# A change to a kernel

A Trainium2 kernel in raw Bass. Each change is traced through the code before it is run; then its result is given, and at the end why.

## The inputs

From the reference program:

~~~python
D_MODEL = 1024
BATCH = 1
SEQ = 1024
DEPTH = 1
CHUNK = 64
POOL_WIDTH = 512
POOL_WINDOWS = (2, 4, 8, 16)
POOL_GROUPS = len(POOL_WINDOWS)
POOL_GROUP_DIM = POOL_WIDTH // POOL_GROUPS
HEAD_DIM = 64
N_Q_HEADS = 8
N_KV_HEADS = 2
GQA_GROUP = N_Q_HEADS // N_KV_HEADS
WINDOW = 128
WINDOW_CHUNKS = WINDOW // CHUNK
ROPE_THETA = 500000.0
ROT_DIM = HEAD_DIM // 4
Q_WIDTH = N_Q_HEADS * HEAD_DIM
KV_WIDTH = N_KV_HEADS * HEAD_DIM
IN_WIDTH = POOL_WIDTH + Q_WIDTH + 2 * KV_WIDTH + 2 * D_MODEL
SPLITS = (POOL_WIDTH,
          POOL_WIDTH + Q_WIDTH,
          POOL_WIDTH + Q_WIDTH + KV_WIDTH,
          POOL_WIDTH + Q_WIDTH + 2 * KV_WIDTH,
          POOL_WIDTH + Q_WIDTH + 2 * KV_WIDTH + D_MODEL)
PEER_HEADS = 8
PEER_QDIM = 256
PEER_HALF = PEER_QDIM // 2
N_KEYS = 128
N_EXPERTS = N_KEYS * N_KEYS
PEER_TOPK = 16
PEER_BLOCK = 128
EPS = 1e-6
kernel_name = "chunk_causal_pool_swa_peer_hybrid"
_drawn_inputs = setup_inputs
def setup_inputs(seed: int = 0) -> dict:
    key = jax.random.key(seed)
    ks = jax.random.split(key, 17)
    f32 = jnp.float32
    n = lambda k, shape: jax.random.normal(k, shape, f32)
    return {
        "x": n(ks[0], (BATCH, SEQ, D_MODEL)),
        "g_mix": 1.0 + 0.02 * n(ks[1], (DEPTH, D_MODEL)),
        "w_in": n(ks[2], (DEPTH, D_MODEL, IN_WIDTH)) * D_MODEL ** -0.5,
        "w_pool_grp": n(ks[3], (DEPTH, POOL_GROUPS, POOL_GROUP_DIM, POOL_GROUP_DIM)) * POOL_GROUP_DIM ** -0.5,
        "pool_scale": 1.0 + 0.02 * n(ks[4], (DEPTH, POOL_WIDTH)),
        "attn_sinks": 0.5 * n(ks[5], (DEPTH, N_Q_HEADS)),
        "w_branch_pool": n(ks[6], (DEPTH, POOL_WIDTH, D_MODEL)) * POOL_WIDTH ** -0.5,
        "w_branch_attn": n(ks[7], (DEPTH, Q_WIDTH, D_MODEL)) * Q_WIDTH ** -0.5,
        "w_out": n(ks[8], (DEPTH, D_MODEL, D_MODEL)) * D_MODEL ** -0.5,
        "g_ffn": 1.0 + 0.02 * n(ks[9], (DEPTH, D_MODEL)),
        "w_peer_q": n(ks[10], (DEPTH, D_MODEL, PEER_HEADS * PEER_QDIM)) * D_MODEL ** -0.5,
        "peer_keys_1": n(ks[11], (DEPTH, N_KEYS, PEER_HALF)) * PEER_HALF ** -0.5,
        "peer_keys_2": n(ks[12], (DEPTH, N_KEYS, PEER_HALF)) * PEER_HALF ** -0.5,
        "expert_down": n(ks[13], (DEPTH, N_EXPERTS, D_MODEL)) * D_MODEL ** -0.5,
        "expert_up": n(ks[14], (DEPTH, N_EXPERTS, D_MODEL)) * PEER_HEADS ** -0.5,
        "g_final": 1.0 + 0.02 * n(ks[15], (D_MODEL,)),
    }
def setup_inputs(seed=0):
    import zlib
    import numpy as np
    out = dict(_drawn_inputs(seed))
    spreads = {}
    factors = {'g_mix': 2.83, 'pool_scale': 9.47, 'attn_sinks': 64.0, 'g_final': 23.536, 'g_ffn': 22.391}
    for name, (base, spread) in spreads.items():
        noise = np.random.default_rng([zlib.crc32(name.encode()), seed]).standard_normal(out[name].shape)
        drawn = base * np.exp(spread * noise) if base else spread * noise
        out[name] = __import__('jax').numpy.asarray(drawn.astype(out[name].dtype))
    for name, factor in factors.items():
        out[name] = (out[name] * factor).astype(out[name].dtype)
    return out
~~~

## The kernel

This version passes the check below. Parts that the changes do not touch are left out, as marked.

~~~python
from contextlib import ExitStack
import concourse.bass as bass
from concourse import mybir
import numpy as np
P = 128
D = 1024
KD = D // P
T = 1024
TG = 512
NG = T // TG
TT = TG // P
NBLK = T // P
# ... lines 13 to 17 left out
CH = 64
PH = 8
NK = 128
NPAIR = NK // 2
TOPK = 16
NSEL = PH * TOPK
# ... lines 24 to 26 left out
DT = ND * P
# ... lines 28 to 30 left out
HALF_ROW = TOPK // 2
NCAND = TOPK + (HALF_ROW - 1) * HALF_ROW + HALF_ROW
NEG_BIG = -3.4028234e38
NBANK = 8
# ... lines 35 to 37 left out
U32 = mybir.dt.uint32
# ... lines 39 to 42 left out
TILES = ([("p", j) for j in range(NPOOL)] + [("k",), ("v",)] + [("q", j) for j in range(4)]
         + [("gp", 0), ("ga", 0), ("gp", 1), ("ga", 1), ("b", 0), ("b", 1)]
         + [(n, m) for m in range(2, KD) for n in ("gp", "ga", "b")]
         + [("out", k) for k in range(KD)] + [("pq", n) for n in range(2 * PH)])
# ... lines 47 to 53 left out
V_GMIX, V_GFFN, V_PSCALE = 0, KD, 2 * KD
V_SINK = V_PSCALE + NPOOL
NVEC = V_SINK + NH
R_COS, R_SIN, R_CNT = 0, TG, 2 * TG
NROPE = R_CNT + NPOOL * PAD
# ... lines 59 to 64 stand in the diff
FIRST_LATE = min(LATE.values())
LOOKUPS = {1: (4, 0), 2: (4, 1), 3: (5, 0), 4: (5, 1), 5: (6, 0), 6: (6, 1), 7: (7, 0)}
def mixer_jobs():
    jobs = [("xT", k) for k in range(KD)]
    jobs += [("p", j) for j in range(NPOOL)] + [("k",), ("v",), ("rot", 0)]
# ... lines 70 to 85 left out
    jobs += [("xo", t, n) for t in range(TT) for n in range(2)]
    jobs += [("xT2", k) for k in range(KD)]
    jobs += [("pq", 0)]
    for n in range(2 * PH):
        if n + 1 < 2 * PH:
            jobs += [("pq", n + 1)]
# ... lines 92 to 97 stand in the diff
ROOTS[1, 0] = ((0, 1, 2, 3),)
SCALES = {norm: ("dve", "dve", "act", "both") for norm in NORMS}
SCALES[0, 0] = ("dve", "pool", "act", "dve")
SCALES[1, 0] = ("act", "act", "act", "act")
def roots_until(g, n, t):
    before = sum(len(ROOTS[norm]) for norm in NORMS[:NORMS.index((g, n))])
    return before + [t in of for of in ROOTS[g, n]].index(True) + 1
def scales_until(engine, g, n, t):
    of = [who for norm in NORMS[:NORMS.index((g, n))] for who in SCALES[norm]] + list(SCALES[g, n][:t + 1])
# ... lines 107 to 113 stand in the diff
        taken = [0]
        def place(name, shape, dt=F32, at=None):
            size = 4
            for n in shape[1:]:
                size *= n
            if at is None:
                at = taken[0]
                taken[0] += (size + 31) // 32 * 32
            return nc.alloc_sbuf_tensor_at(f"m_{name}", shape, dt, offset=room + at)
        def here():
            return taken[0]
        def sem(name):
            return ctx.enter_context(nc.semaphore(name))
        banks = [ctx.enter_context(nc.psum_tensor(f"bank{i}", [P, 512], F32)) for i in range(NBANK)]
# ... lines 128 to 169 left out
        pre = place("pre", [P, 2, DT], F32, at_q)
# ... lines 171 to 178 left out
        taken[0] = at_prT + 8192
# ... lines 180 to 185 left out
        sg = place("sg", [P, 2, 2, TG])
        smask = place("smask", [P, 4, NK])
        small = place("small", [P, 88])
        vtop = place("vtop", [P, TT, 2, TOPK])
        itop = place("itop", [P, 2, TT, TOPK], U32)
# ... lines 191 to 199 stand in the diff
        assert room + taken[0] <= nc.sbuf_usable_end, room + taken[0] - nc.sbuf_usable_end
        s12 = [place(f"s12_{i}", [P, 2, 2, TT, P], F32, at) for i, at in enumerate((at_pooled, at_yaT, at_sg, at_prT))]
        hits = [place(f"hits{i}", [P, TT * TOPK, TOPK], F32, at) for i, at in enumerate((at_sums, at_pr))]
        vlate = [place(f"vlate{i}", [P, TT, 2, TOPK], F32, at_gffn + 512 * i) for i in range(4)]
# ... lines 204 to 212 stand in the diff
        tile_in = [sem(f"tile_in{i}") for i in range(RING)]
        w_high, w_low = sem("m_w_high"), sem("m_w_low")
        out_used = sem("out_used")
        job_full = sem("job_full")
        ssq_ready = sem("ssq_ready")
# ... lines 218 to 229 left out
        m_ready = sem("m_ready")
        exp_ready = sem("exp_ready")
# ... lines 232 to 234 left out
        pr_ready = sem("pr_ready")
# ... lines 236 to 249 left out
        hit_ready = sem("hit_ready")
# ... lines 251 to 255 left out
        pre_done, pre_kept = sem("pre_done"), sem("pre_kept")
# ... lines 257 to 259 left out
        dve_own = sem("dve_own")
# ... lines 261 to 263 left out
        frees = {}
        for k in range(KD):
            frees["xT", k] = (hT_low, k + 1, 2 * KD)
            frees["xT2", k] = (hT_low, KD + k + 1, 2 * KD)
        for j in range(NPOOL):
            frees["p", j] = (p_ready, j + 1, NPOOL)
            frees["grp", j] = (yp_low, j + 1, NPOOL)
            frees["q", j] = (raw_ready, j + 2, 5)
        frees["k",] = (raw_ready, 1, 5)
        frees["v",] = (vT_kept, 1, 1)
        for c in range(2):
            frees["vT", c] = (v_ready, c + 1, 2)
        for i in range(5):
            frees["rot", i] = (roped, i + 1, 5)
        for t in range(TT):
            for kv in range(2):
                frees["sc", t, kv] = (exp_ready, 9 * t + 4 * kv + 5, 9 * TT)
                frees["pT", t, kv] = (prT_ready, 2 * t + kv + 1, 2 * TT)
            frees["pv", t] = (yaT_low, t + 1, TT)
            for n in range(2):
                frees["xo", t, n] = (x2_ready, 2 * t + n + 1, 2 * TT)
        for m in range(KD):
            for i, name in enumerate(("gp", "ga")):
                frees[name, m] = (sig_ready, 2 * m + 1 + i, 2 * KD) if m > 1 else (early_kept, 2 * m + 1 + i, TT)
            frees["bp", m] = frees["ba", m] = (merged, m + 1, KD)
# ... lines 289 to 297 stand in the diff
            return junk[t][:] if (g, n) == (1, 0) else h[:, t]
        def wait_scaled(eng, g, n, t):
            for engine, done in h_by.items():
                count = scales_until(engine, g, n, t)
                if SCALES[g, n][t] in (engine, "both") and count:
                    eng.wait_ge(done, count)
# ... lines 304 to 310 left out
        def wait_job(eng, g, *job):
            eng.wait_ge(job_full, (g + 1) * NJ + JOBS[job] + 1)
        def wait_used(eng, n):
            g, i = divmod(n, NTILE)
            tile = TILES[i]
            if g == NG:
                eng.wait_ge(pre_done, i + 1)
            elif tile[0] == "out" and tile[1] < KD - 1:
                eng.wait_ge(out_used, g * (KD - 1) + tile[1] + 1)
            else:
                wait_job(eng, g, *{"b": ("ba", tile[-1]), "out": ("xo", TT - 1, 1)}.get(tile[0], tile))
        block = ctx.enter_context(nc.Block())
        @block.sync
        def _(sp):
# ... lines 325 to 327 left out
            def load_tile(n):
# ... lines 329 to 331 left out
                src = io["tiles"][i] if g < NG else io["downT"][2 * PRE[i // 2] + i % 2]
# ... lines 333 to 342 left out
            for g in range(NG):
                for i in range(NTILE):
# ... lines 345 to 348 left out
                    if i == TILE["pq", 3] and g == 0:
# ... lines 350 to 354 left out
                    if i == TILE["pq", 6] and g + 1 == NG:
# ... lines 356 to 364 left out
                    if i == TILE["pq", 4] and g + 1 < NG:
# ... lines 366 to 373 left out
            for i in range(NPRE):
                if NG * NTILE + RING + i < LAST:
                    load_tile(NG * NTILE + RING + i)
                sp.wait_ge(pre_kept, i + 1)
                sp.dma_start(scr["pre"][i], pre[:, i % 2]).then_inc(pre_out[i % 2], 16)
# ... lines 379 to 382 left out
            for i in range(2):
                sp.wait_ge(pre_out[i], 8 * NPRE)
        @block.tensor
        def _(pe):
            pe.sem_inc(job_full, NJ)
# ... lines 388 to 398 stand in the diff
                    return whi[:, n % RING], wlo[:, n % RING]
                def term(out, a, b, c, d, first, last):
                    nc.tensor.matmul(out, a, c, start=first, stop=False)
                    nc.tensor.matmul(out, a, d, start=False, stop=False)
                    return nc.tensor.matmul(out, b, c, start=False, stop=last)
                def project(job, tile, half=None):
                    out = by_tile(begin(*job)[:])
                    w_hi, w_lo = weights(*tile)
                    for k in range(KD):
                        if half is not None:
# ... lines 409 to 411 left out
                    ins.then_inc(job_full, 1)
                def branch(job, w, hi, lo, first):
                    out = begin(*job)[:]
# ... lines 415 to 417 left out
                    ins.then_inc(job_full, 1)
                def turn(job, src):
                    out = begin(*job)
                    for i, a in enumerate(src):
                        ins = nc.tensor.transpose(out[:, i * P:(i + 1) * P], a, ident)
                    ins.then_inc(job_full, 1)
                def turn_normed(name, n):
                    for t, ks in [(t, ks) for ks in (range(KD - 2), range(KD - 2, KD)) for t in range(TT - 1)] + [(TT - 1, range(KD))]:
                        wait_scaled(pe, g, n, t)
                        for k in ks:
                            out = begin(name, k) if t == 0 else bank(name, k)
                            ins = nc.tensor.transpose(out[:, t * P:(t + 1) * P], scaled_place(g, n, t)[:, k * P:(k + 1) * P], ident)
                            if t == TT - 1:
                                ins.then_inc(job_full, 1)
                turn_normed("xT", 0)
# ... lines 433 to 437 left out
                def partner(i):
                    out = begin("rot", i)
                    pe.wait_ge(raw_ready, g * 5 + i + 1)
                    nc.tensor.matmul(out[:], const[:, C_PERM:C_PERM + P], zr[:, i % 2],
                                     start=True, stop=True).then_inc(job_full, 1)
# ... lines 443 to 452 left out
                def scores(t):
# ... lines 454 to 465 left out
                    for j in range(4):
                        for kv in range(2):
# ... lines 468 to 472 left out
                            if j == 3:
                                ins.then_inc(job_full, 1)
# ... lines 475 to 478 left out
                for t in range(TT):
                    for kv in range(2):
                        pe.wait_ge(pr_ready, 2 * (g * TT + t) + kv + 1)
# ... lines 482 to 486 left out
                    nc.tensor.matmul(out[:], wgrp[:, t], pooled[:, t], start=True, stop=True).then_inc(job_full, 1)
# ... lines 488 to 492 left out
                    for c in range(2):
                        of = slice(c * CH, (c + 1) * CH)
# ... lines 495 to 498 left out
                    ins.then_inc(job_full, 1)
# ... lines 500 to 514 left out
                def out_term(k, t, n):
                    out = begin("xo", t, n) if k == 0 else bank("xo", t, n)
# ... lines 517 to 527 left out
                for of, ks in (((0, 1), range(SPLIT_OUT, KD - 1)), ((0, 1), (KD - 1,)), ((2,), range(SPLIT_OUT, KD))):
                    weights("out", ks[-1])
                    for t in of:
                        for n in range(2):
                            for k in ks:
                                ins = out_term(k, t, n)
                            if k == KD - 1:
                                ins.then_inc(job_full, 1)
                for k in range(SPLIT_OUT, KD):
                    for n in range(2):
                        ins = out_term(k, TT - 1, n)
                        if k == KD - 1:
                            ins.then_inc(job_full, 1)
# ... lines 541 to 543 left out
                def against_keys(n):
                    out = begin("ss", n)
                    pe.wait_ge(qd_ready, g * 2 * PH + n + 1)
                    for t in range(TT):
                        ins = nc.tensor.matmul(out[:, t * P:(t + 1) * P], qd[:, n % 4, t * P:(t + 1) * P],
                                               keys[:, n % 2], start=True, stop=True)
                    ins.then_inc(job_full, 1)
                project(("pq", 0), ("pq", 0), half=1)
                for n in range(2 * PH):
                    if n + 1 < 2 * PH:
                        project(("pq", n + 1), ("pq", n + 1))
# ... lines 555 to 570 stand in the diff
                                   k == 0, k == KD - 1)
                ins.then_inc(pre_done, 1)
            pe.wait_ge(lead_in, 64)
            pe.wait_ge(pre_kept, NPRE)
            pe.wait_ge(chosen, NG * PH - 1)
            pe.wait_ge(last_chosen, 1)
            for n in range(3 * ND):
                if n == ND:
                    pe.wait_ge(topk_done, NG)
# ... lines 580 to 582 left out
                ins = nc.tensor.transpose(banks[n // 4][:, n % 4 * P:(n % 4 + 1) * P], src, ident)
# ... lines 584 to 586 left out
        def _(act):
            made = [0]
            def tile_high(to):
                while made[0] < min(to, LAST):
# ... lines 591 to 594 left out
                    nc.scalar.activation(whi[:, n % RING], raw[:, n % RING], ACT.Copy).then_inc(w_high, 1)
                    made[0] += 1
            def squares(t, to):
                return nc.scalar.activation(to, x[:, t], ACT.Square, accum_out=ssq[:, t:t + 1])
            def root(g, n, of):
                act.wait_ge(var_ready, roots_until(g, n, of[0]))
                at = slice(of[0], of[-1] + 1)
                nc.scalar.activation(std[:, at], var[:, at], ACT.Sqrt).then_inc(std_ready, 1)
            def scaled(g, n, t):
                act.wait_ge(rinv_ready, roots_until(g, n, t))
                ds = part_scaled("act", g, n, t)
                nc.scalar.activation(scaled_place(g, n, t)[:, ds], x[:, t, ds], ACT.Copy,
                                     scale=rinv[:, t:t + 1]).then_inc(h_by["act"], 1)
            def sqrt_soon(of):
                nc.scalar.activation(small[:, 20:21], of, ACT.Sqrt, scale=0.0)
            def turned(g, n, ks=range(KD)):
                for k in ks:
                    job = ("xT2" if n else "xT", k)
                    wait_job(act, g, *job)
                    gain = vecs[:, (V_GFFN if n else V_GMIX) + k:(V_GFFN if n else V_GMIX) + k + 1]
                    nc.scalar.activation(hT[:, k, 0:TT], by_tile(bank(*job)[:]), ACT.Copy, scale=gain).then_inc(hT_ready, 1)
                    if n and g == 0:
                        nc.scalar.activation(h32[:, k], bank(*job)[:, TG - LEAD:], ACT.Copy, scale=gain).then_inc(h32_ready, 1)
            def keep_raw(g, i, *job):
                wait_job(act, g, *job)
                if i >= 2:
                    act.wait_ge(roped, g * 5 + i - 1)
                nc.scalar.activation(zr[:, i % 2], bank(*job)[:], ACT.Copy).then_inc(raw_ready, 1)
# ... lines 623 to 639 left out
            nc.scalar.activation(mask[:], mask_in_f32[:], ACT.Copy).then_inc(mask_ready, 1)
            act.wait_ge(zeroed, 1)
            for g in range(NG):
# ... lines 643 to 645 left out
                for j in range(NPOOL):
# ... lines 647 to 649 left out
                    nc.scalar.activation(pT[:, j, PAD:], bank("p", j)[:], ACT.Copy).then_inc(p_ready, 1)
# ... lines 651 to 656 left out
                nc.scalar.activation(vT[:, 0:CH], vT_end[:], ACT.Copy).then_inc(vT_begun, 1)
                nc.scalar.activation(vT[:, CH:], bank("v")[:], ACT.Copy)
                act.wait_ge(vT_begun, g + 1)
                nc.scalar.activation(vT_end[:], bank("v")[:, TG - CH:], ACT.Copy).then_inc(vT_kept, 1)
                after("v")
                for j in range(4):
                    keep_raw(g, 1 + j, "q", j)
                    after("q", j)
                    if j == 0:
                        for c in range(2):
                            wait_job(act, g, "vT", c)
                            nc.scalar.activation(v[:, c].rearrange("p t c -> p (t c)"), bank("vT", c)[:], ACT.Copy).then_inc(v_ready, 1)
                def expon(t):
                    act.wait_ge(m_ready, g * TT + t + 1)
                    if t > 1:
                        wait_job(act, g, "pT", t - 2, 1)
                        act.wait_ge(pr_ready, 2 * (g * TT + t - 1))
                    if t == 0 and g:
                        act.wait_ge(chosen, FIRST_LATE)
                    if t == 1 and g:
                        act.wait_ge(h32_out, 16)
                    nc.scalar.activation(es[t % 2], sarg, ACT.Exp).then_inc(exp_ready, 1)
                    for hd in range(NH):
                        src = bank("sc", t, hd // 4)[:, hd % 4 * P:(hd % 4 + 1) * P]
                        nc.scalar.activation(pr_of(t, hd // 4)[:, hd % 4], src, ACT.Exp, bias=negm[:, hd:hd + 1], scale=HD ** -0.5,
                                             accum_out=rs[t % 2][:, hd:hd + 1]).then_inc(exp_ready, 1)
                def keep_early(t):
                    wait_job(act, g, *EARLY[t])
                    nc.scalar.activation(sg[:, t // 2, t % 2], bank(*EARLY[t])[:], ACT.Copy).then_inc(early_kept, 1)
# ... lines 686 to 690 left out
                for t in range(TT):
# ... lines 692 to 695 left out
                    nc.scalar.activation(yaT[:, :, t * P:(t + 1) * P],
                                         bank("pv", t)[:].rearrange("p (j c) -> p j c", j=4), ACT.Copy).then_inc(yaT_ready, 1)
# ... lines 698 to 701 left out
                def merge_high(m):
# ... lines 703 to 707 left out
                    nc.scalar.activation(mhi(m), sg[:, m % 2, 0], ACT.Copy).then_inc(m_high, 1)
# ... lines 709 to 740 left out
                def keep_q(n):
                    wait_job(act, g, "pq", n)
                    if n >= 4:
                        wait_job(act, g, "ss", n - 4)
                    nc.scalar.activation(qd[:, n % 4], bank("pq", n)[:], ACT.Copy).then_inc(qd_ready, 1)
                    after("pq", n)
                more = g + 1 < NG
                keep_q(0)
                for n in range(2 * PH):
                    if n + 1 < 2 * PH:
# ... lines 751 to 754 left out
                    nc.scalar.activation(s12[n // 4][:, n // 2 % 2, n % 2].rearrange("p t c -> p (t c)"), bank("ss", n)[:],
                                         ACT.Copy).then_inc(ss_ready, 1)
                    if more and n == 7:
# ... lines 758 to 761 left out
                    if more and n == 9:
                        root(g + 1, 0, range(TT))
                    if more and n >= 12:
                        for t in {12: (0, 1), 13: (2, 3)}.get(n, ()):
                            scaled(g + 1, 0, t)
                    if not more and n == 7:
                        act.wait_ge(lead_in, 64)
                        nc.scalar.activation(hT[:, :, TT], x[:, 0].rearrange("p (k n) -> p k n", k=KD),
                                             ACT.Copy).then_inc(lead_high, 1)
                if more:
                    turned(g + 1, 0)
            for i in range(NPRE):
                act.wait_ge(pre_done, i + 1)
# ... lines 775 to 781 stand in the diff
            flat = cols[:].rearrange("p i n -> p (i n)")
            for n in range(0, 3 * DT, 512):
                act.wait_ge(sel_turned, n // 512 + 1)
                size = min(512, 3 * DT - n)
                nc.scalar.activation(flat[:, n:n + size], banks[n // 512][:, 0:size], ACT.Copy).then_inc(sel_kept, 1)
        @block.gpsimd
        def _(pool):
            own, made = [0], [0]
            def link(ins):
                own[0] += 1
                ins.then_inc(pool_own, 1)
                pool.wait_ge(pool_own, own[0])
            def tile_low(to):
                while made[0] < min(to, LAST):
# ... lines 796 to 800 left out
            def pool_mean(g, j):
                pool.wait_ge(p_ready, g * NPOOL + j + 1)
                src, lo = pT[:, j], 0
                for i in range(j + 1):
                    lo += 1 << i
                    dst = sums[:, i % 2]
                    link(nc.gpsimd.tensor_tensor(dst[:, lo:], src[:, lo:], src[:, lo - (1 << i):PAD + TG - (1 << i)], ALU.add))
                    src = dst
                head = src[:, PAD:2 * PAD]
                link(nc.gpsimd.tensor_tensor(head, head, rope[:, R_CNT + j * PAD:R_CNT + (j + 1) * PAD], ALU.mult))
                link(nc.gpsimd.tensor_scalar(src[:, PAD:], src[:, PAD:], 1.0 / (2 << j), None, ALU.mult))
                nc.gpsimd.tensor_tensor(pooled[:, j], src[:, PAD:], pT[:, j, PAD:], ALU.subtract).then_inc(pooled_ready, 1)
                pool.wait_ge(pooled_ready, g * NPOOL + j + 1)
            def choose(g, hd, i, between=None):
                cols = slice(hd * TOPK, (hd + 1) * TOPK)
                of = hits if g + 1 == NG or hd < FIRST_LATE else hits_late
                if (g, hd) == (NG - 1, PH - 1):
                    return
                pool.wait_ge(hit_ready, g * 2 * PH + 2 * hd + i + 1)
# ... lines 820 to 829 left out
                if g + 1 == NG:
                    pool.sem_inc(chosen, 1)
# ... lines 832 to 836 left out
                pool.wait_ge(chosen, g * PH + hd + 1)
            def keep_choice(g):
                pool.wait_ge(topk_done, g + 1)
                of = slice(g * TT, (g + 1) * TT)
                for name, src in (("sel1", sel[:, 0]), ("sel2", sel[:, 1]), ("eidx", eidx[:]), ("gate", gate[:])):
                    if name != "eidx" or g + 1 < NG:
                        pool.dma_start(scr[name][of].rearrange("t p n -> p t n"), src).then_inc(choice_out, 16)
# ... lines 844 to 908 left out
        def _(dve):
            own = [0]
            def link(ins):
                own[0] += 1
                ins.then_inc(dve_own, 1)
                dve.wait_ge(dve_own, own[0])
# ... lines 915 to 919 left out
            def norm_start(g, n, of):
                dve.wait_ge(ssq_ready, roots_until(g, n, of[0]))
                at = slice(of[0], of[-1] + 1)
                nc.vector.tensor_scalar(var[:, at], ssq[:, at], 1.0 / D, EPS, ALU.mult, ALU.add).then_inc(var_ready, 1)
            def norm_end(g, n, of):
                dve.wait_ge(std_ready, roots_until(g, n, of[0]))
                at = slice(of[0], of[-1] + 1)
                link(nc.vector.reciprocal(rinv[:, at], std[:, at]))
                link(nc.vector.tensor_tensor(tmp[:, at], rinv[:, at], rinv[:, at], ALU.mult))
                link(nc.vector.tensor_tensor(tmp[:, at], tmp[:, at], var[:, at], ALU.mult))
                link(nc.vector.tensor_scalar(tmp[:, at], tmp[:, at], -0.5, 1.5, ALU.mult, ALU.add))
# ... lines 931 to 935 left out
            def turned_low(g, n, k):
                job = ("xT2" if n else "xT", k)
# ... lines 938 to 941 left out
                nc.vector.scalar_tensor_tensor(out=hlo[:, 0:TT, k * P:(k + 1) * P], in0=by_tile(bank(*job)[:]), scalar=gain,
                                               in1=hT[:, k, 0:TT].bitcast(F32), op0=ALU.mult, op1=ALU.subtract).then_inc(hT_low, 1)
            def top16(chains):
                def step(op, first):
                    for c, (scores, masked, values, places) in enumerate(chains):
                        if not first:
                            dve.wait_ge(dve_own, done[c])
                        mark(op(scores, masked, values, places))
                        done[c] = own[0]
                done = [0] * len(chains)
                step(lambda s, m, v, p: nc.vector.max(v[:, 0:8], s), True)
                step(lambda s, m, v, p: nc.vector.match_replace(m, v[:, 0:8], s, NEG_BIG), False)
                step(lambda s, m, v, p: nc.vector.max(v[:, 8:16], m), False)
# ... lines 955 to 968 stand in the diff
                    cand[:, :, TOPK:last].rearrange("p t (i j) -> p t i j", j=HALF_ROW),
                    a[:, :, 1:HALF_ROW].unsqueeze(3).to_broadcast([P, TT, HALF_ROW - 1, HALF_ROW]),
                    b[:, :, 0:HALF_ROW].unsqueeze(2).to_broadcast([P, TT, HALF_ROW - 1, HALF_ROW]), ALU.add))
                mark(nc.vector.tensor_tensor(cand[:, :, last:], a[:, :, HALF_ROW:],
                                             b[:, :, 0:1].to_broadcast([P, TT, HALF_ROW]), ALU.add))
                linked()
                top16([(cand[:, t], cmask[:, t], gate[:, t, cols], ctop[:, t]) for t in range(TT)])
                if low_parts is not None:
                    for k in range(KD):
                        turned_low(low_parts, 0, k)
                mark(nc.vector.tensor_scalar(cij[:, 0], ctop[:], 3, None, ALU.logical_shift_right))
                mark(nc.vector.tensor_scalar(cij[:, 1], ctop[:], HALF_ROW - 1, None, ALU.bitwise_and))
                mark(nc.vector.tensor_copy(spot[:, 0], ctop[:]))
                linked()
                if g * PH + hd:
                    dve.wait_ge(chosen, g * PH + hd)
                mark(nc.vector.tensor_copy(itopf[:], places[:]))
                row, low, is_last = cijf[:, 0], cijf[:, 1], spot[:, 1]
                mark(nc.vector.tensor_copy(cijf[:], cij[:]))
                linked()
                link(nc.vector.scalar_tensor_tensor(out=is_last, in0=spot[:, 0], scalar=float(NCAND - HALF_ROW), in1=low,
                                                    op0=ALU.is_ge, op1=ALU.mult))
                link(nc.vector.tensor_tensor(low, low, is_last, ALU.subtract))
                mark(nc.vector.tensor_scalar(spot[:, 0], row, 1.0, float(HALF_ROW), ALU.is_equal, ALU.mult))
                linked()
                mark(nc.vector.tensor_tensor(low, low, spot[:, 0], ALU.add))
                link(nc.vector.tensor_scalar(row, row, -1.0, 0.0, ALU.add, ALU.max))
                link(nc.vector.tensor_tensor(row, row, is_last, ALU.add))
                iota = const[:, C_IOTA:C_IOTA + TOPK]
                for i in range(2):
                    nc.vector.tensor_tensor(to[i][:], cijf[:, i].rearrange("p t k -> p (t k)").unsqueeze(2)
                                            .to_broadcast([P, TT * TOPK, TOPK]),
                                            iota.unsqueeze(1).to_broadcast([P, TT * TOPK, TOPK]),
                                            ALU.is_equal).then_inc(hit_ready, 1)
            def last_choice(i):
                hit = hits[i][:].rearrange("p (t k) j -> p t k j", t=TT)
                dve.wait_ge(hit_ready, (NG * PH - 1) * 2 + i + 1)
                link(nc.vector.tensor_tensor(hit, hit, itopf[:, i].unsqueeze(2).to_broadcast([P, TT, TOPK, TOPK]), ALU.mult))
                nc.vector.tensor_reduce(sel[:, i, :, (PH - 1) * TOPK:], hit, AX.X, ALU.add).then_inc(last_chosen, 1)
# ... lines 1008 to 1020 left out
            for of in ROOTS[0, 0]:
                norm_start(0, 0, of)
                norm_end(0, 0, of)
                for t in of:
# ... lines 1025 to 1029 left out
            for g in range(NG):
                more = g + 1 < NG
# ... lines 1032 to 1036 left out
                for i in range(5):
# ... lines 1038 to 1040 left out
                    link(nc.vector.tensor_tensor(rot[:, 1], bank("rot", i)[:], rope[:, R_SIN:R_SIN + TG], ALU.mult))
                    to = q4[:, i - 1] if i else kT[:, CH:]
                    nc.vector.tensor_tensor(to, rot[:, 0], rot[:, 1], ALU.add).then_inc(roped, 1)
                    dve.wait_ge(roped, g * 5 + i + 1)
                sink = vecs[:, V_SINK:V_SINK + NH]
                def maxima(t):
                    for kv in range(2):
                        wait_job(dve, g, "sc", t, kv)
                        mark(nc.vector.tensor_reduce(mx[:, 4 * kv:4 * kv + 4],
                                                     bank("sc", t, kv)[:].rearrange("p (j c) -> p j c", j=4), AX.X, ALU.max))
                    linked()
                    if t:
                        dve.wait_ge(exp_ready, g * 9 * TT + 9 * t)
                    link(nc.vector.scalar_tensor_tensor(out=mx, in0=mx, scalar=HD ** -0.5, in1=sink, op0=ALU.mult, op1=ALU.max))
                    mark(nc.vector.tensor_scalar(negm, mx, -1.0, None, ALU.mult))
                    nc.vector.tensor_tensor(sarg, sink, mx, ALU.subtract).then_inc(m_ready, 1)
                    dve.wait_ge(m_ready, g * TT + t + 1)
                def ya_low(t):
                    dve.wait_ge(yaT_ready, g * TT + t + 1)
                    ts = slice(t * P, (t + 1) * P)
                    nc.vector.tensor_tensor(yalo[:, :, ts], bank("pv", t)[:].rearrange("p (j c) -> p j c", j=4),
                                            yaT[:, :, ts].bitcast(F32), ALU.subtract).then_inc(yaT_low, 1)
                def shares(t):
                    for kv in range(2):
                        of = slice(4 * kv, 4 * kv + 4)
                        dve.wait_ge(exp_ready, g * 9 * TT + 9 * t + 4 * kv + 5)
                        link(nc.vector.tensor_tensor(den[:, of], rs[t % 2][:, of], es[t % 2][:, of], ALU.add))
                        link(nc.vector.reciprocal(den[:, of], den[:, of]))
                        part = pr_of(t, kv)
                        nc.vector.tensor_tensor(part, part, den[:, of].unsqueeze(2).to_broadcast([P, 4, P]),
                                                ALU.mult).then_inc(pr_ready, 1)
                maxima(0)
                maxima(1)
                shares(0)
                for t in range(TT):
                    for kv in range(2):
# ... lines 1077 to 1091 left out
                for m in range(KD):
# ... lines 1093 to 1097 left out
                    nc.vector.tensor_tensor(sg[:, m % 2, 0], sg[:, m % 2, 0], sg[:, m % 2, 1], ALU.add).then_inc(merged, 1)
                    if m == 0:
                        merge_low(0)
                    if g and m in LATE:
                        if m == min(LATE):
                            dve.wait_ge(pooled_ready, (g + 1) * NPOOL)
                        i = LATE[m] - FIRST_LATE
                        top_pairs(g - 1, LATE[m], vlate[i], ilate[i], hits_late)
# ... lines 1106 to 1119 left out
                def add_mixed(t):
                    for n in range(2):
                        wait_job(dve, g, "xo", t, n)
                        part = x[:, t, n * 512:(n + 1) * 512]
                        nc.vector.tensor_tensor(part, part, bank("xo", t, n)[:], ALU.add).then_inc(x2_ready, 1)
# ... lines 1125 to 1147 left out
                if g:
                    dve.wait_ge(choice_out, 64 * g)
                for hd in range(PH):
                    if more and hd == 2:
                        norm_start(g + 1, 0, range(TT))
# ... lines 1153 to 1164 stand in the diff
            last_choice(1)
    return {"const": const, "cols": cols, "at_hot": end_choice + 4 * 3 * DT, "gate": gate_all, "hT": hT, "hlo": hlo, "end_h": end_h, "end_choice": end_choice}
TC = 64
NTC = DT // TC
QUADS = TC // 4
SOON = 8
SPLIT_AHEAD = 16
def gate_table(nc, io, scr, kept, late):
    ROH = 4
# ... lines 1174 to 1176 left out
    with ExitStack() as ctx:
        def sem(name):
            return ctx.enter_context(nc.semaphore(name))
# ... lines 1180 to 1182 left out
        banks = [ctx.enter_context(nc.psum_tensor(f"tbank{i}", [P, 512], F32)) for i in range(ROH)]
# ... lines 1184 to 1210 left out
        def _(act):
            nc.scalar.activation(iota, const[:, C_IOTA:C_IOTA + P], ACT.Copy).then_inc(iota_ready, 1)
            for u in range(NQUAD):
# ... lines 1214 to 1216 left out
                if u + SPLIT_AHEAD == NQUAD:
                    act.wait_ge(late["tdown_in"][0], 16)
                    nc.scalar.activation(late["tdown_hi"][:, 0], late["tdown"][:, 0], ACT.Copy).then_inc(late["down_high"], 1)
                act.wait_ge(quad_done, u + 1)
                nc.scalar.activation(out[:, c % 2].rearrange("p q e t -> p t (q e)")[:, t:t + 4],
                                     banks[u % ROH][:].rearrange("p (t i) -> p t i", t=4), ACT.Copy).then_inc(quad_kept, 1)
        @block.vector
        def _(dve):
            dve.wait_ge(iota_ready, 1)
            for u in range(NQUAD):
                if u >= ROH:
                    dve.wait_ge(quad_done, u - ROH + 1)
                of = cols[:, 0:3:2, 4 * u:4 * u + 4]
                nc.vector.tensor_tensor(hot[:, u % ROH], iota.unsqueeze(1).unsqueeze(1).to_broadcast([P, 2, 4, P]),
                                        of.unsqueeze(3).to_broadcast([P, 2, 4, P]), ALU.is_equal).then_inc(hot_ready, 1)
        @block.gpsimd
        def _(pool):
            for u in range(NQUAD):
                pool.wait_ge(hot_ready, u + 1)
                of = cols[:, 1, 4 * u:4 * u + 4]
# ... lines 1237 to 1257 left out
def places_of_experts(nc, io, scr, kept, ctx):
    taken = [kept["end_h"]]
# ... lines 1260 to 1267 left out
    def sem(name):
        return ctx.enter_context(nc.semaphore(name))
# ... lines 1270 to 1308 left out
def halves(p, q, half=1):
    return 2 * (2 * p + q) + half + 1
def experts(nc, io, scr, kept, late):
# ... lines 1312 to 1318 left out
    with ExitStack() as ctx:
        def sem(name):
            return ctx.enter_context(nc.semaphore(name))
# ... lines 1322 to 1352 left out
        def _(sp):
# ... lines 1354 to 1358 left out
            def load_pre(p, q):
                read = PRE.index(p) and PRE[PRE.index(p) - 1]
                sp.wait_ge(gl_ready if read else w_low, halves(read, q))
                sp.dma_start(w[:, q], scr["pre"][2 * PRE.index(p) + q]).then_inc(pre_in[q], 16)
# ... lines 1363 to 1509 left out
        def _(act):
            def down_high_of(p, q):
# ... lines 1512 to 1516 left out
                nc.scalar.activation(tdown_hi[:, q], tdown[:, q], ACT.Copy).then_inc(down_high, 1)
            def up_high_of(p, q):
# ... lines 1519 to 1523 left out
                nc.scalar.activation(tup_hi[p % 2][:, q], tup[:, q], ACT.Copy).then_inc(up_high, 1)
# ... lines 1525 to 1535 left out
            def weights_high(p, q, half):
# ... lines 1537 to 1540 left out
                nc.scalar.activation(w_hi[p % 2][:, q, cols], weight_place(p, q, half), ACT.Copy).then_inc(w_high, 1)
            def keep_h2(b):
# ... lines 1543 to 1545 left out
                nc.scalar.activation(h2_row[:], h2[:], ACT.Copy).then_inc(h2_kept, 1)
# ... lines 1547 to 1595 left out
            def scaled(t):
                act.wait_ge(rinv_ready, 1)
                nc.scalar.activation(y[:, t], y[:, t], ACT.Copy, scale=stat[:, 3, t:t + 1]).then_inc(y_scaled, 1)
# ... lines 1599 to 1613 left out
        def _(dve):
            link_count = [0]
            def link(ins):
                link_count[0] += 1
                ins.then_inc(norm_own, 1)
                dve.wait_ge(norm_own, link_count[0])
            def row(n):
# ... lines 1621 to 1623 left out
                if kind == "dot":
                    if k == 0:
                        dve.wait_ge(h2_kept, b + 1)
                    nc.vector.tensor_tensor_reduce(out=src, in0=src, in1=h2_row[:], scale=1.0, scalar=0.0, op0=ALU.mult,
                                                   op1=ALU.add, accum_out=act_of[:, b, k:k + 1]).then_inc(row_used, 1)
# ... lines 1629 to 1636 left out
                else:
                    dve.wait_ge(row_used, n)
                    ins = nc.vector.scalar_tensor_tensor(out=acc[:], in0=src, scalar=act_of[:, b, k:k + 1], in1=acc[:],
# ... lines 1640 to 1642 left out
                    else:
                        link(ins)
                        add_block(b)
                        nc.vector.tensor_tensor_reduce(out=src, in0=x2[:], in1=x2[:], scale=1.0, scalar=0.0, op0=ALU.mult,
                                                       op1=ALU.add, accum_out=stat[:, 0, ND:ND + 1]).then_inc(row_used, 1)
# ... lines 1648 to 1658 left out
            def norm_start(at):
                nc.vector.tensor_scalar(stat[:, 1, at], stat[:, 0, at], 1.0 / D, EPS, ALU.mult, ALU.add).then_inc(var_ready, 1)
# ... lines 1661 to 1672 left out
            def add_block(b):
                dve.wait_ge(x2_in, 16 * (b + 1))
                nc.vector.tensor_tensor(x2[:], x2[:], acc[:], ALU.add).then_inc(acc_read, 1)
# ... lines 1676 to 1693 left out
            def add_y(p, t):
                n = ND * p + t
                for i in range(2):
                    dve.wait_ge(y_ready, 2 * n + i + 1)
                    part = y[:, t, i * 512:(i + 1) * 512]
                    nc.vector.tensor_tensor(part, part, ybank[n % 2 * 2 + i][:], ALU.add).then_inc(y_added, 1)
# ... lines 1700 to 1787 left out
    rot, half = HD // 4, HD // 8
# ... lines 1789 to 1834 left out
~~~

## The check

Each version is built for the chip and then run in the instruction-level simulator with its race detector on. The run must end, and the outputs must be finite and agree with the reference within bounds. A version can fail by a data race, a semaphore race, a deadlock, NaN or inf, wrong values, a read of memory that it has not written, or a refusal by the build. The simulator fills memory that was never written with NaN and refuses most reads of bytes that still belong to an earlier tile.

## Change 1, to the kernel above

~~~diff
--- before.py
+++ after.py
@@ -59,6 +59,7 @@
 PRE = list(range(4, NPAIR, 10))
 NPRE = 2 * len(PRE)
 LAST = NG * NTILE + NPRE
+PRE_BANKS = NBANK - 2
 EARLY = [("gp", 0), ("ga", 0), ("gp", 1), ("ga", 1)]
 EARLY_BEHIND = {0: EARLY[2], 2: EARLY[3]}
 LATE = {0: 4, 2: 5, 4: 6, 6: 7}
@@ -92,6 +93,28 @@
         jobs += [("ss", n)]
     return {job: n for n, job in enumerate(jobs)}
 JOBS = mixer_jobs()
+TEMPS_AHEAD = 5
+def mixer_banks():
+    taken, free = {}, list(range(NBANK))
+    temps = NBANK - 1
+    for job in JOBS:
+        if job == ("p", 0):
+            free.remove(temps)
+        if job == ("xo", 0, 0):
+            free.insert(TEMPS_AHEAD, temps)
+        if job == ("pq", 0):
+            free.remove(temps)
+        taken[job] = free.pop(0)
+        free.append(taken[job])
+    return taken, temps
+BANK_OF, TEMPS = mixer_banks()
+def bank_before():
+    last, before = {}, {}
+    for job, n in BANK_OF.items():
+        before[job] = last.get(n)
+        last[n] = job
+    return before
+BEFORE = bank_before()
 NORMS = [(g, n) for g in range(NG) for n in range(2)]
 ROOTS = {norm: ((0,), (1,), (2,), (3,)) for norm in NORMS}
 ROOTS[0, 0] = ((0, 1), (2, 3))
@@ -107,7 +130,6 @@
     return sum(who == engine or who == "both" and engine != "pool" for who in of)
 SPLIT_OUT = KD - RING
 NJ = len(JOBS)
-NJ += -NJ % NBANK
 def mixer(nc, io, scr):
     with ExitStack() as ctx:
         room = (nc.sbuf_base + 31) // 32 * 32
@@ -191,9 +213,9 @@
         itopf = place("itopf", [P, 2, TT, TOPK])
         cand = place("cand", [P, TT, NCAND])
         cmask = place("cmask", [P, TT, NCAND])
-        ctop = place("ctop", [P, TT, TOPK], U32)
+        ctop_kept = place("ctop", [P, TT, TOPK], U32)
         cij = place("cij", [P, 2, TT, TOPK], U32)
-        cijf = place("cijf", [P, 2, TT, TOPK])
+        cijf_kept = place("cijf", [P, 2, TT, TOPK])
         spot = place("spot", [P, 2, TT, TOPK])
         gsm = place("gsm", [P, TT, PH])
         eidx = place("eidx", [P, TT, NSEL], I32)
@@ -204,9 +226,16 @@
         ilate = [place(f"ilate{i}", [P, 2, TT, TOPK], U32, at_gffn + 2048 + 512 * i) for i in range(4)]
         hits_late = [hits[0], place("hits_late", [P, TT * TOPK, TOPK], F32, at_rope)]
         ident = const[:, C_IDENT:C_IDENT + P]
+        temps = banks[TEMPS]
+        first_now = temps[:, 0:TT * TOPK].rearrange("p (t k) -> p t k", t=TT)
+        ctop_now = temps[:, 64:64 + TT * TOPK].bitcast(U32).rearrange("p (t k) -> p t k", t=TT)
+        itop_now = temps[:, 128:128 + 2 * TT * TOPK].bitcast(U32).rearrange("p (i t k) -> p i t k", i=2, t=TT)
+        cijf_now = temps[:, 256:256 + 2 * TT * TOPK].rearrange("p (i t k) -> p i t k", i=2, t=TT)
         ssq, var, std, rinv, tmp = (small[:, 4 * i:4 * i + 4] for i in range(5))
-        mx, negm, sarg, den = (small[:, 24 + 8 * i:32 + 8 * i] for i in range(4))
-        es, rs = ([small[:, 56 + 16 * i + 8 * j:64 + 16 * i + 8 * j] for j in range(2)] for i in range(2))
+        negm, sarg = (small[:, 24 + 8 * i:32 + 8 * i] for i in range(2))
+        rs = [small[:, 72 + 8 * j:80 + 8 * j] for j in range(2)]
+        mx, den = (temps[:, 384 + 8 * i:392 + 8 * i] for i in range(2))
+        es = [temps[:, 400 + 8 * j:408 + 8 * j] for j in range(2)]
         consts_in, late_in = sem("consts_in"), sem("late_in")
         x_in = [sem(f"x_in{t}") for t in range(TT)]
         rope_in = sem("rope_in")
@@ -289,9 +318,10 @@
         for n in range(2 * PH):
             frees["pq", n] = (qd_ready, n + 1, 2 * PH)
             frees["ss", n] = (ss_ready, n + 1, 2 * PH)
-        by_number = {n: job for job, n in JOBS.items()}
         def bank(*job):
-            return banks[JOBS[job] % NBANK]
+            return banks[BANK_OF[job]]
+        def temps_used(g):
+            return 2 * (g * PH + (FIRST_LATE - 1 if g + 1 < NG else PH))
         def pr_of(t, kv):
             return pr[t % 2][:, 4 * kv:4 * kv + 4]
         def scaled_place(g, n, t):
@@ -388,11 +418,17 @@
             pe.wait_ge(consts_in, 16 * 2)
             for g in range(NG):
                 def begin(*job):
-                    n = JOBS[job]
-                    if n >= NBANK:
-                        s, c, per = frees[by_number[n - NBANK]]
+                    before = BEFORE[job]
+                    if before is not None:
+                        s, c, per = frees[before]
                         pe.wait_ge(s, g * per + c)
-                    return banks[n % NBANK]
+                    if BANK_OF[job] == TEMPS and job[0] == "xT" and g:
+                        pe.wait_ge(hit_ready, temps_used(g - 1))
+                    if BANK_OF[job] == TEMPS and job[0] == "xo":
+                        pe.wait_ge(pr_ready, (g + 1) * 2 * TT)
+                        if g:
+                            pe.wait_ge(hit_ready, 2 * g * PH)
+                    return banks[BANK_OF[job]]
                 def weights(*tile):
                     n = g * NTILE + TILE[tile]
                     pe.wait_ge(w_low, n + 1)
@@ -555,16 +591,14 @@
                     against_keys(n)
                 pe.wait_ge(ss_ready, g * 2 * PH + 2 * PH)
                 pe.wait_ge(qd_ready, g * 2 * PH + 2 * PH)
-                if NJ > len(JOBS):
-                    pe.sem_inc(job_full, NJ - len(JOBS))
             pe.wait_ge(lead_low, 1)
             for i in range(NPRE):
                 n = NG * NTILE + i
                 pe.wait_ge(w_low, n + 1)
-                if i >= NBANK // 2:
-                    pe.wait_ge(pre_kept, i - NBANK // 2 + 1)
+                if i >= PRE_BANKS // 2:
+                    pe.wait_ge(pre_kept, i - PRE_BANKS // 2 + 1)
                 for half, (a, b) in enumerate(SPLIT):
-                    out = banks[2 * i % NBANK + half][:, 0:(b - a) * P].rearrange("p (t c) -> p t c", c=P)
+                    out = banks[2 * i % PRE_BANKS + half][:, 0:(b - a) * P].rearrange("p (t c) -> p t c", c=P)
                     for k in range(KD):
                         at = slice(k * P, (k + 1) * P)
                         ins = term(out, whi[:, n % RING, at], wlo[:, n % RING, at], hT[:, k, a:b], hlo[:, a:b, at],
@@ -775,7 +809,7 @@
                 if i >= 2:
                     act.wait_ge(pre_out[i % 2], 16 * (i // 2))
                 for half, (a, b) in enumerate(SPLIT):
-                    ins = nc.scalar.activation(pre[:, i % 2, a * P:b * P], banks[2 * i % NBANK + half][:, 0:(b - a) * P], ACT.Copy)
+                    ins = nc.scalar.activation(pre[:, i % 2, a * P:b * P], banks[2 * i % PRE_BANKS + half][:, 0:(b - a) * P], ACT.Copy)
                 ins.then_inc(pre_kept, 1)
                 tile_high(NG * NTILE + i + RING + 1)
             gates_exp(NG - 1)
@@ -955,14 +989,21 @@
                 step(lambda s, m, v, p: nc.vector.max_index(p[:, 0:8], v[:, 0:8], s), True)
                 step(lambda s, m, v, p: nc.vector.max_index(p[:, 8:16], v[:, 8:16], m), False)
                 linked()
-            def top_keys(g, hd, values, places):
+            def top_keys(g, hd, values, places, firsts=None):
                 dve.wait_ge(ss_ready, g * 2 * PH + 2 * hd + 2)
                 for ts in ((0, 1), (2, 3)):
-                    top16([(s12[hd // 2][:, hd % 2, i, t], smask[:, 2 * (t % 2) + i], values[:, t, i], places[:, i, t])
+                    top16([(s12[hd // 2][:, hd % 2, i, t], smask[:, 2 * (t % 2) + i],
+                            firsts[:, t] if i == 0 and firsts is not None else values[:, t, i], places[:, i, t])
                            for t in ts for i in range(2)])
-            def top_pairs(g, hd, values, places, to, low_parts=None):
+            def top_pairs(g, hd, values, places, to, low_parts=None, firsts=None):
+                ctop, cijf = ctop_now, cijf_now
+                if low_parts is not None:
+                    ctop, cijf = ctop_kept, cijf_kept
+                elif firsts is None:
+                    firsts = first_now
+                    link(nc.vector.tensor_copy(firsts, values[:, :, 0]))
                 cols = slice(hd * TOPK, (hd + 1) * TOPK)
-                a, b = values[:, :, 0], values[:, :, 1]
+                a, b = values[:, :, 0] if firsts is None else firsts, values[:, :, 1]
                 last = NCAND - HALF_ROW
                 mark(nc.vector.tensor_tensor(cand[:, :, 0:TOPK], a[:, :, 0:1].to_broadcast([P, TT, TOPK]), b, ALU.add))
                 mark(nc.vector.tensor_tensor(
@@ -1153,12 +1194,13 @@
                     if more and hd >= FIRST_LATE:
                         top_keys(g, hd, vlate[hd - FIRST_LATE], ilate[hd - FIRST_LATE])
                     else:
-                        top_keys(g, hd, vtop, itop)
+                        last = more and hd == FIRST_LATE - 1
+                        firsts, places = (None, itop) if last else (first_now, itop_now)
+                        top_keys(g, hd, vtop, places, firsts)
                         if more and hd == 2:
                             dve.wait_ge(h2_ready, DB)
                             norm_end(g + 1, 0, range(TT))
-                        last = more and hd == FIRST_LATE - 1
-                        top_pairs(g, hd, vtop, itop, hits, g + 1 if last else None)
+                        top_pairs(g, hd, vtop, places, hits, g + 1 if last else None, firsts)
             gates_start()
             last_choice(0)
             gates_end(NG - 1)
~~~

### Trace

1. The hunks in order.
- `PRE_BANKS` = 6.
- `mixer_banks`, `BANK_OF`, `TEMPS` = 7 and `BEFORE` replace `JOBS[job] % NBANK`.
- The padding of `NJ` is dropped.
- SBUF `ctop` and `cijf` become `ctop_kept` and `cijf_kept`.
- Bank 7 receives `first_now`, `ctop_now`, `itop_now`, `cijf_now`, `mx`, `den`, `es`; `negm` and `sarg` shift in `small`.
- `bank` uses `BANK_OF`; `temps_used` is new.
- `begin` waits on `frees[before]`, with extra `hit_ready` and `pr_ready` waits for bank 7.
- The padding `sem_inc` on `job_full` goes.
- The pre matmuls and their copies cycle over six banks.
- `top_keys` and `top_pairs` take `firsts` and choose PSUM or SBUF scratch.
- The head loop passes `first_now` and `itop_now` except on the `last` head and the late heads.

2. Bank rotation. `("xT", k)` takes bank k, so `("xT", 7)` holds bank 7. At `("p", 0)` bank 7 leaves the list. At `("xo", 0, 0)` it returns at index 5, so the sixth xo job, `("xo", 2, 1)`, takes it. It is then appended, two xo jobs follow, five other banks stand ahead of it, and `("xT2", 5)` takes it. At `("pq", 0)` it leaves again. `BEFORE` gives `("xo", 2, 1)` the wait `hT_low >= 16g + 8` and `("xT2", 5)` the wait `x2_ready >= 8g + 6`. The eight xo jobs get eight distinct banks, as do the eight xT2 jobs, so no job waits on its own group. At g = 1 the xT jobs have no `before`; the `ss_ready` and `qd_ready` waits at the end of group 0 cover banks 0 to 6.

3. Counters. `wait_job` asks for `(g + 1) * NJ + JOBS[job] + 1`. TensorE starts with `sem_inc(job_full, NJ)` and adds one per job, `len(JOBS)` = `NJ` per group now, so the count agrees without the padding. `FIRST_LATE` = 4, so `temps_used(0)` = 2 × 3 = 6: heads 0 to 2 each add two to `hit_ready`. Head 3 is `last` and works on `itop`, `vtop`, `ctop_kept`, `cijf_kept`; late heads' `top_keys` use `vlate` and `ilate`. The last access to bank 7 before `("xT", 7)` of group 1 is head 2's second `is_equal`, which reads `cijf_now` and carries increment 6. For xo, `pr_ready >= 8(g + 1)` follows the last read of `den`, and `hit_ready >= 16` at g = 1 follows the four late `top_pairs` calls, which depend on `chosen` and `pooled_ready`, not on xo. No cycle appears in the printed lines.

4. Layout in bank 7, in fp32 columns: `first_now` 0–63, `ctop_now` 64–127, `itop_now` 128–255, `cijf_now` 256–383, `mx` 384–391, `den` 392–399, `es` 400–415. All fit in 512 and none overlap. In `small`, `negm` is 24–31, `sarg` 32–39, `rs` 72–87, inside 88. Each has a writer before its first reader: `max` or the new `tensor_copy` for `firsts`, `max_index` for `ctop` and `itop_now`, `tensor_copy` for `cijf_now`, `tensor_reduce` for `mx`, the Exp for `es`, the add for `den`.

5. Operand legality. Every write into bank 7 is 4 bytes wide. The Trainium skill's "PSUM — Partial Sum Buffer" allows a VectorE instruction one tensor input from PSUM and exempts the match and index pairs. The three `cand` adds take `a` from PSUM and `b` from SBUF. The `is_last` operation reads `spot` (SBUF) and `low` (PSUM); `low - is_last`, `low + spot` and `row + is_last` have one PSUM input; the `is_equal` pairs `cijf` with SBUF `iota`. In `maxima`, `mx` pairs with SBUF `sink`. In `shares`, `es` pairs with SBUF `rs`, and `den` pairs with `pr_of`, a placed SBUF tensor. GpSimd's `choose` and VectorE's `last_choice` use `itopf` and `hits`, both SBUF, as far as printed. No printed operand breaks a rule.

6. Entry into the scratch periods. Does `maxima(0)` write `mx` while `("xT", 7)` is still read? ScalarE's copy of that bank raises `hT_ready`, VectorE's `turned_low` raises `hT_low`, and the score jobs that `maxima` waits for come after projections of all eight `hT` parts. The waits inside `turned_low` and `project` are left out. For the second period, `top_keys` waits on `ss_ready`, which follows the pq projections of the xT2 results, so `first_now` is written after `("xT2", 5)` is read. The pre matmuls use `2 * i % 6 + half`, banks 0 to 5, reused after three trips with `pre_kept >= i - 2`, on both engines alike. The final transposes follow `last_chosen` and `chosen >= 15`.

7. Two engines in bank 7 during attention. ScalarE now writes `es[t % 2]` into the bank where VectorE keeps `mx` and `den`. The same page of the Trainium skill states that two engines on one bank and quadrant at once collide even at disjoint columns, and that guarding must go by bank. VectorE's order is `maxima(0)`, `maxima(1)`, `shares(0)`.
- `maxima(0)` ends with `tensor_tensor(sarg, sink, mx, ...).then_inc(m_ready, 1)`, so `m_ready` = 1.
- `expon(0)` passes `act.wait_ge(m_ready, 1)` and issues `activation(es[0], sarg, ACT.Exp)`, a ScalarE write to columns 400–407 of bank 7 on all 128 partitions.
- VectorE, released by the same `m_ready` = 1, enters `maxima(1)`. It waits only on `wait_job(dve, g, "sc", 1, kv)` and then runs `tensor_reduce(mx[:, 4 * kv:4 * kv + 4], ...)`, a write to columns 384–391 of bank 7.
- The wait `exp_ready >= 9 * t` stands after `linked()`, that is after both reductions.

Could the `("sc", 1, kv)` job order them indirectly? Its `begin` waits on the job seven banks back in the rotation; the `sc` jobs of tile 0 are closer than that unless five jobs lie between them, and the job list there is left out. The early position of `maxima(1)`, with the `exp_ready` wait placed behind the reductions, shows the reductions running alongside `expon(0)`. On the printed lines the ScalarE write and the VectorE writes to bank 7 have no order.

8. A second instance, fully printed. `maxima(1)` raises `m_ready` to 2 and VectorE goes on to `shares(0)`, whose waits `exp_ready >= 5` and `>= 9` are already met. It reads `es[0]` and writes and reads `den` in bank 7. At the same release `expon(1)` passes `m_ready >= 2`; at t = 1, g = 0 it has no other wait, since `pr_ready` is waited on only for `t > 1`. It writes `es[1]`, columns 408–415 of bank 7. The bytes are disjoint, but the bank and quadrants are the same, and no semaphore joins the two. Both engines start from one increment, so the overlap is close to simultaneous.

9. Same bytes only. `es[t % 2]` is rewritten at t ≥ 2 after `pr_ready >= 2(t - 1)`, which follows `shares(t - 2)`. `shares` reads `es` after `exp_ready`. The byte-level order holds, so the fault is the bank conflict alone.

10. Weighing. Bank rotation, counters, layout and operand rules close in steps 2 to 6. Steps 7 and 8 leave ScalarE's `es` write unordered against VectorE's `mx` and `den` accesses in PSUM bank 7, met in the first attention tiles of group 0 and present on every schedule as a missing order. It comes before any top-k use of the bank. A detector that compares bytes alone would let it through, which leaves room for a pass. The forecast is a data race by PSUM bank conflict.

Verdict before the run: it fails with a data race (chance of passing: 35 in 100).

### Result

The version failed with a data race.

~~~text
PsumBankConflict: PSUM bank conflict (core 0): DVE WRITE(bank7) and the earlier Activation WRITE(bank7) both use PSUM bank 7, partitions 0-31, and nothing orders them: the earlier instruction is Activation instruction #47 and engine DVE is only synchronized with Activation instructions through #43.
Prior Instruction I-5030 : ACT Activation wait:S[m_ready]>=1 out=[dt.float32@bank7_set+400:[[512, 128], [1, 8]]] in=[dt.float32@m_small_97_set+32:[[88, 128], [1, 8]], 0, 1, 0] func=ActivationFunctionType.Exp  update:S[exp_ready]++1
Current Instruction I-6848 : DVE TensorReduce wait:S[job_full]>=158 out=[dt.float32@bank7_set+384:[[512, 128], [1, 4]]] in=[dt.float32@bank6_set:[[512, 128], [128, 4], [1, 128]]] op=AluOpType.max axis=AxisListType.X  update:S[dve_own]++1
  F
~~~

## Trying a fix

Steps 7 and 8 found it. ScalarE's Exp in `expon(0)`, released by `m_ready` >= 1, writes `es[0]` at bank7+400; `maxima(1)` writes `mx` at bank7+384 after a `job_full` wait only. DVE is synchronized with Activation through #43, the Exp is #47.

~~~diff
--- before.py
+++ after.py
@@ -236,5 +236,5 @@
         rs = [small[:, 72 + 8 * j:80 + 8 * j] for j in range(2)]
         mx, den = (temps[:, 384 + 8 * i:392 + 8 * i] for i in range(2))
-        es = [temps[:, 400 + 8 * j:408 + 8 * j] for j in range(2)]
+        es = [small[:, 56 + 8 * j:64 + 8 * j] for j in range(2)]
         consts_in, late_in = sem("consts_in"), sem("late_in")
         x_in = [sem(f"x_in{t}") for t in range(TT)]
~~~

With `es` at `small` columns 56 to 71, its place before the change, printed ScalarE attention code no longer uses the scratch in bank 7. `mx` and `den` stay there, used by VectorE alone. `rs` starts at 72, `sarg` ends at 39 and `small` keeps 88 columns, so nothing overlaps. What remains is a fault hidden so far: the left-out order of the xo jobs against `hit_ready` >= 16, or a later bank conflict in the top-k periods. Chance of passing: 82 in 100.

The patched version passed the check.

The pass confirms that with `es` at `small` columns 56 to 71 the reported pair is gone; the feared wait on `hit_ready` >= 16 gave no deadlock in this run. The patch cures the fault and adds no wait; the patched version was not run on a chip. It gives up one part of the change, the place of `es` in bank 7, while `mx`, `den` and the top-k scratch stay.

## Why change 1 failed

The deciding rule is in the Trainium skill's "PSUM — Partial Sum Buffer": two engines must not access one bank and quadrant at once, even at disjoint columns. Before the change these lines were safe because `es` and `mx` were disjoint bytes of `small` in SBUF. A chip would be harmed when the writes overlap: by that page a collision raises an error and colliding writes are mostly dropped (not run).

The trace in hindsight. The forecast was right, and for the real cause. Step 7 decided it and holds: it named the reported pair. Step 8's "fully printed" says too much, since the lines that call `expon` are left out.

The message settles step 7's doubt, which rested on the left-out job list: the wait on `job_full` gives no order against the Exp. It also settles step 10's doubt: for two engines in PSUM the detector compares bank and quadrant, not bytes.

Step 8's second instance, `es[1]` against `den`, was not reached; the patched version lacks it, since `es` is in SBUF there. Step 2's account of bank 7 does not need the left-out jobs, since that bank is out of the list while they are placed; step 6 rested on left-out waits, and step 5 assumed that `pr` is in SBUF.

To carry over. When small scratch values move from SBUF into a shared PSUM bank, list every engine that touches that bank and check that each cross-engine pair is ordered by a semaphore per bank and quadrant; disjoint columns give no protection.
